# One trunk layer: gated linear recurrence, sliding-window attention, squared-ReLU feed-forward

A Trainium2 kernel in Tile, and a series of changes to it. Each change is traced through the code, then its result is given.

The kernel unrolls one stream of weight chunks into ticks. The sync queue loads the first four chunks into the `start` pool and each later chunk into `raws`, the scalar and vector engines split it into `hi` and `lo` parts, and the tensor engine accumulates each chunk's 16 contraction slices in PSUM tiles. In every tick any load and the `split_hi` and `split_lo` calls come first, then the evacuations in `due`, then the weight matmuls, then the steps registered with `at_post`, then those registered with `at_pe`. These side steps compute the gated recurrence in four groups of two heads, the attention pairs and the normalisations between the weight matmuls. Pools that open and close reuse memory between phases, and Tile derives the semaphores from the order in which the code reads and writes each tile.

## The inputs

The reference program's inputs, by name, type and shape:

~~~text
x: float32 [1, 256, 2048]
norm_mix: float32 [1, 2048]
w_in: float32 [1, 2048, 9472]
lb_logits: float32 [1, 1024]
hg_norm: float32 [1, 128]
q_norm: float32 [1, 64]
k_norm: float32 [1, 64]
sinks: float32 [1, 16]
w_hg_out: float32 [1, 1024, 2048]
w_at_out: float32 [1, 1024, 2048]
w_out: float32 [1, 2048, 2048]
norm_ffn: float32 [1, 2048]
w_up: float32 [1, 2048, 8192]
w_down: float32 [1, 8192, 2048]
~~~

## The kernel

This version passes the check below.

~~~python
import math
from contextlib import ExitStack
import numpy as np
import concourse.bass as bass
import concourse.tile as tile
from concourse import mybir
from concourse._compat import with_exitstack
F32 = mybir.dt.float32
F32R = mybir.dt.float32r
I32 = mybir.dt.int32
AF = mybir.ActivationFunctionType
ALU = mybir.AluOpType
AX = mybir.AxisListType
PSUM = bass.MemoryType.PSUM
P = 128
T = 256
D = 2048
KT = D // P
EPS = 1e-6
HG_HEADS = 8
AT_HEADS = 16
CHUNK = 64
D_FF = 8192
LN2 = math.log(2.0)
N_IN = 74
N_UP = D_FF // P
N_DOWN = 2 * KT * 2
C_ID, C_DIST, C_MASK = 0, 128, 512
R_D, R_ONES, R_BLK = 0, 512, 640
C_W = 640
R_W = 768
P_NM, P_NF, P_LB, P_HGN, P_QN, P_KN, P_SINK = 0, 16, 32, 40, 41, 42, 43
P_W = 59
@with_exitstack
def trunk_kernel(
    ctx: ExitStack,
    tc: tile.TileContext,
    x: bass.AP,
    par: bass.AP,
    cst: bass.AP,
    csr: bass.AP,
    w_in: bass.AP,
    w_mix: bass.AP,
    w_out: bass.AP,
    w_up: bass.AP,
    w_down: bass.AP,
    out: bass.AP,
):
    nc = tc.nc
    ctx.enter_context(tc.manual_schedule())
    base = ctx.enter_context(tc.tile_pool(name="base", bufs=1))
    raws = ctx.enter_context(tc.tile_pool(name="raws", bufs=4))
    split = ctx.enter_context(tc.tile_pool(name="split", bufs=4))
    ev = ctx.enter_context(tc.tile_pool(name="ev", bufs=2))
    psm = ctx.enter_context(tc.tile_pool(name="psm", bufs=4, space=PSUM))
    pss = ctx.enter_context(tc.tile_pool(name="pss", bufs=4, space=PSUM))
    chunks = (
        [w_in[i] for i in range(N_IN)]
        + [w_mix[i] for i in range(KT)]
        + [w_out[i] for i in range(KT)]
        + [w_up[i] for i in range(N_UP // 2)]
        + [w_down[i] for i in range(N_DOWN // 2)]
        + [w_up[i] for i in range(N_UP // 2, N_UP)]
        + [w_down[i] for i in range(N_DOWN // 2, N_DOWN)]
    )
    S_MIX = N_IN
    S_OUT = S_MIX + KT
    S_FF = S_OUT + KT
    S_END = len(chunks)
    AHEAD = 3
    N_START = 4
    T_START = 10
    START_LEAD = 4
    params = base.tile([P, P_W], F32, name="params")
    consts = base.tile([P, C_W], F32, name="consts")
    cr = base.tile([P, R_W], F32R, name="cr")
    rstd = base.tile([P, T], F32, name="rstd")
    lb = base.tile([P, HG_HEADS], F32, name="lb")
    omlb = base.tile([P, HG_HEADS], F32, name="omlb")
    kn8 = base.tile([P, 1], F32, name="kn8")
    ident = consts[:, C_ID : C_ID + P]
    cum = (cr[:, R_D : R_D + 384], cr[:, R_D + P : R_D + P + 384])
    ones = cr[:, R_ONES : R_ONES + P]
    blk64 = cr[:, R_BLK : R_BLK + P]
    dist = consts[:, C_DIST : C_DIST + 384]
    mask = consts[:, C_MASK : C_MASK + P].bitcast(I32)
    hgn = params[:, P_HGN : P_HGN + 1]
    qng = params[:, P_QN : P_QN + 1]
    kng = params[:, P_KN : P_KN + 1]
    raw_of, hi_of, lo_of = {}, {}, {}
    def load(i):
        if i < S_END:
            raw_of[i] = raws.tile([P, KT, P], F32, tag="raw", name=f"raw{i}")
            nc.sync.dma_start(raw_of[i], chunks[i])
    def split_hi(h):
        i, q = divmod(h, 2)
        if N_START <= i < S_END:
            hi = hi_of[h] = split.tile([P, 8, P], F32R, tag="hi", bufs=4, name=f"hi{h}")
            nc.scalar.copy(hi, raw_of[i][:, 8 * q : 8 * q + 8, :])
    def split_lo(h):
        i, q = divmod(h, 2)
        if N_START <= i < S_END:
            lo = lo_of[h] = split.tile([P, 8, P], F32R, tag="lo", bufs=3, name=f"lo{h}")
            nc.vector.tensor_sub(lo, raw_of[i][:, 8 * q : 8 * q + 8, :], hi_of[h].bitcast(F32))
    def split_act(dst, src, slot_hi=0, slot_lo=1, eng=None):
        if eng is None:
            nc.scalar.copy(dst[..., slot_hi, :], src)
        else:
            eng.tensor_copy(dst[..., slot_hi, :], src)
        nc.vector.tensor_sub(dst[..., slot_lo, :], src, dst[..., slot_hi, :].bitcast(F32))
    def mm_part(ps, act, k0, hi, lo, first, last):
        n = hi.shape[1]
        for k in range(n):
            nc.tensor.matmul(
                ps,
                lhsT=hi[:, k, :],
                rhs=act[:, k0 + k, :, :].rearrange("p a t -> p (a t)"),
                start=(first and k == 0),
                stop=False,
            )
            nc.tensor.matmul(
                ps[:, T : 2 * T],
                lhsT=lo[:, k, :],
                rhs=act[:, k0 + k, 0, :],
                start=False,
                stop=(last and k == n - 1),
            )
    def psum_main(i):
        return psm.tile([P, 2 * T], F32, tag="mm", name=f"mm{i}")
    def psum_side(n):
        return pss.tile([P, 512], F32, tag="sd", name=n)
    def total(ps, n):
        t = ev.tile([P, T], F32, tag="t", name=f"t{n}")
        s = ev.tile([P, T], F32, tag="s", bufs=3, name=f"s{n}")
        nc.scalar.copy(t, ps[:, T : 2 * T])
        nc.vector.tensor_add(s, ps[:, 0:T], t)
        return s
    def mean_eps(ps, n, v):
        nc.vector.tensor_scalar(v, ps, 1.0 / n, EPS, ALU.mult, ALU.add)
        return v
    def rsqrt_start(v, new, name):
        r, t = new(f"r_{name}"), new(f"t_{name}")
        nc.scalar.activation(r, v, AF.Ln)
        nc.scalar.activation(r, r, AF.Exp, scale=-0.5)
        nc.scalar.activation(t, r, AF.Square)
        return v, r, t
    def rsqrt_finish(v, r, t):
        nc.vector.scalar_tensor_tensor(t, t, -0.5, v, ALU.mult, ALU.mult)
        nc.vector.scalar_tensor_tensor(r, t, 1.5, r, ALU.add, ALU.mult)
        return r
    pools = {}
    def open_pool(name, bufs):
        st = ExitStack()
        pools[name] = (st, st.enter_context(tc.tile_pool(name=name, bufs=bufs)))
        return pools[name][1]
    def close_pool(name):
        pools.pop(name)[0].close()
    pe_side, post = {}, {}
    def at_pe(s, f):
        pe_side.setdefault(s, []).append(f)
    def at_post(s, f):
        post.setdefault(s, []).append(f)
    acts = {}
    def new_act(key, tag):
        acts[key] = base.tile([P, KT, 2, T], F32R, tag=tag, name=key)
        return acts[key]
    hT = new_act("hT", "A")
    xs = base.tile([P, KT, 2, T], F32, tag="C", name="xs")
    xv = xs[:, :, 0, :]
    sqv = xs[:, :, 1, :]
    nc.scalar.preload_act_table(AF.Exp)
    nc.scalar.dma_start(params, par)
    ap_pool = open_pool("aq", 1)
    aqz = ap_pool.tile([P, 8, T], F32, name="aqz")
    akz = ap_pool.tile([P, T], F32, name="akz")
    avz = ap_pool.tile([P, T], F32, name="avz")
    avt = ap_pool.tile([P, 2, P], F32, name="avt")
    start = open_pool("start", 6)
    cr0 = aqz[:, 0:3, :].rearrange("p j t -> p (j t)")
    raw0 = [start.tile([P, KT, P], F32, bufs=1, name=f"raw{i}") for i in range(N_START)]
    def load_x(lo, hi):
        nc.sync.dma_start(xv[:, lo:hi, :], x[:, lo:hi, :])
    def load_w(i, q):
        nc.sync.dma_start(raw0[i][:, 4 * q : 4 * q + 4, :], chunks[i][:, 4 * q : 4 * q + 4, :])
    load_x(0, 1)
    load_w(0, 0)
    load_x(1, 4)
    for i in range(1, N_START):
        load_w(i, 0)
    for q in range(1, 4):
        load_x(4 * q, 4 * q + 4)
        for i in range(N_START):
            load_w(i, q)
    load(N_START)
    load(N_START + 1)
    nc.sync.dma_start(cr0, csr)
    nc.sync.dma_start(consts, cst)
    load(N_START + 2)
    def x_part(lo, hi):
        for k in range(lo, hi):
            g = params[:, P_NM + k : P_NM + k + 1]
            nc.scalar.activation(hT[:, k, 0, :], xv[:, k, :], AF.Copy, scale=g)
            nc.vector.scalar_tensor_tensor(
                hT[:, k, 1, :], xv[:, k, :], g, hT[:, k, 0, :].bitcast(F32), ALU.mult, ALU.subtract
            )
        nc.gpsimd.tensor_mul(sqv[:, lo:hi, :], xv[:, lo:hi, :], xv[:, lo:hi, :])
    units = [(i, q) for q in range(4) for i in range(N_START)]
    start_w = {}
    def start_split(n):
        if n >= len(units):
            return
        i, q = units[n]
        if i == 0 and q > 0:
            x_part(4 * q, 4 * q + 4)
            nc.gpsimd.tensor_add(sqv[:, 0:4, :], sqv[:, 0:4, :], sqv[:, 4 * q : 4 * q + 4, :])
        src = raw0[i][:, 4 * q : 4 * q + 4, :]
        hi = start.tile([P, 4, P], F32R, tag="shi", name=f"shi{n}")
        lo = start.tile([P, 4, P], F32R, tag="slo", name=f"slo{n}")
        nc.scalar.copy(hi, src)
        nc.vector.tensor_sub(lo, src, hi.bitcast(F32))
        start_w[n] = hi, lo
    x_part(0, 1)
    start_split(0)
    x_part(1, 4)
    for n in range(1, START_LEAD):
        start_split(n)
    def fold_squares():
        for n in (2, 1):
            nc.gpsimd.tensor_add(sqv[:, 0:n, :], sqv[:, 0:n, :], sqv[:, n : 2 * n, :])
    def constants():
        nc.vector.tensor_copy(cr, cr0)
        nc.vector.tensor_scalar(kn8, kng, 0.125, None, ALU.mult)
    def lower_bounds():
        logit = params[:, P_LB : P_LB + HG_HEADS]
        nc.vector.tensor_sub(lb, logit, logit)
        nc.scalar.activation(lb, lb, AF.Exp)
        nc.scalar.preload_act_table(AF.Sqrt)
        nc.vector.reciprocal(omlb, lb)
        nc.vector.tensor_mul(lb, lb, omlb)
        nc.vector.tensor_sub(lb, lb, lb)
        nc.vector.tensor_scalar(omlb, lb, -1.0, 1.0, ALU.mult, ALU.add)
    def sums(ps, lhsT, hi, lo):
        nc.tensor.matmul(ps, lhsT=lhsT, rhs=hi, start=True, stop=False)
        nc.tensor.matmul(ps, lhsT=lhsT, rhs=lo, start=False, stop=True)
    def rstd_tile(src, name):
        box = {}
        def parts():
            box["p"] = ev.tile([P, 2, T], F32R, tag="q", bufs=1, name=f"q_{name}")
            split_act(box["p"], src())
        def pe():
            box["ps"] = psum_side(f"ms_{name}")
            sums(box["ps"][:, 0:T], ones, box["p"][:, 0, :], box["p"][:, 1, :])
        def fin():
            v = ev.tile([P, T], F32, tag="t", name=f"v_{name}")
            r = ev.tile([P, T], F32, tag="s", bufs=3, name=f"r_{name}")
            nc.vector.tensor_scalar(v, box["ps"][:, 0:T], 1.0 / D, EPS, ALU.mult, ALU.add)
            nc.scalar.activation(r, v, AF.Sqrt)
            nc.vector.reciprocal(rstd, r)
            nc.vector.tensor_mul(r, rstd, rstd)
            nc.vector.tensor_mul(r, r, v)
            nc.vector.tensor_scalar(r, r, -0.5, 1.5, ALU.mult, ALU.add)
            nc.vector.tensor_mul(rstd, rstd, r)
        return parts, pe, fin
    parts, pe, fin = rstd_tile(lambda: sqv[:, 0, :], "1")
    at_post(2, lower_bounds)
    at_post(8, constants)
    at_post(6, fold_squares)
    at_post(8, parts)
    at_pe(8, pe)
    at_post(9, fin)
    evac = {}
    def evac_z(ps, n, dst):
        s = total(ps, n)
        nc.gpsimd.tensor_mul(dst, s, rstd)
    hg = {}
    def to_hgrn():
        close_pool("start")
        hg["pool"] = hp = open_pool("hg", 1)
        hg["aT"] = [hp.tile([P, 4, P], F32, name=f"aT{i}") for i in range(2)]
        for t in hg["aT"]:
            nc.gpsimd.memset(t, 0.0)
    def group(g):
        b = 8 * g
        H = (2 * g, 2 * g + 1)
        st = {}
        def g2(n):
            return hg["pool"].tile([P, 2, T], F32, tag="g2", bufs=9, name=f"{n}_{g}")
        def g2r(n):
            return hg["pool"].tile([P, 4, P], F32R, tag="g2", bufs=9, name=f"{n}_{g}")
        def zt():
            if "z" not in st:
                st["z"] = hg["pool"].tile([P, 6, T], F32, tag="z", bufs=2, name=f"z_{g}")
            return st["z"]
        def vt():
            if "vT" not in st:
                st["vT"] = hg["pool"].tile([P, 2, T], F32, tag="vT", name=f"vT_{g}")
            return st["vT"]
        for j in range(6):
            evac[b + j] = [(1, 0, lambda ps, n, j=j: evac_z(ps, n, zt()[:, j, :]))]
        for j in range(2):
            evac[b + 6 + j] = [(1, 0, lambda ps, n, j=j: evac_z(ps, n, vt()[:, j, :]))]
        def post_sig():
            z = zt()
            sg = st["sg"] = hg["pool"].tile([P, 4, T], F32, tag="sg", name=f"sg_{g}")
            nc.scalar.activation(z[:, 0:2, :], z[:, 0:2, :], AF.Sigmoid)
            nc.scalar.activation(sg, z[:, 2:6, :], AF.Sigmoid)
        def post_fg():
            z = zt()
            for i, h in enumerate(H):
                nc.vector.tensor_scalar(
                    z[:, i, :], z[:, i, :], omlb[:, h : h + 1], lb[:, h : h + 1], ALU.mult, ALU.add
                )
            small = st["small"] = hg["pool"].tile([P, 2, T], I32, tag="g2", bufs=9, name=f"small_{g}")
            nc.vector.tensor_scalar(small, z[:, 0:2, :], 2.0**-60, None, ALU.is_lt)
        def post_ln():
            fg = zt()[:, 0:2, :]
            lf, lfb = g2("lf"), g2("lfb")
            nc.scalar.activation(lfb, fg, AF.Ln, scale=2.0**62)
            nc.scalar.activation(lf, fg, AF.Ln)
            nc.scalar.preload_act_table_set("natural_log_exp_and_others")
            st.update(lf=lf, lfb=lfb)
        def post_guard():
            z = zt()
            nc.gpsimd.tensor_scalar(st["lfb"], st["lfb"], -62.0 * LN2, None, ALU.add)
            kf = st["kf"] = g2("kf")
            nc.gpsimd.tensor_scalar(kf, z[:, 0:2, :], -1.0, 1.0, ALU.mult, ALU.add)
            nc.gpsimd.tensor_mul(z[:, 2:6, :], z[:, 2:6, :], st["sg"])
        def post_pick():
            nc.vector.copy_predicated(st["lf"], st["small"], st["lfb"])
        def pe7():
            ps = psum_side(f"lfT_{g}")
            for t in range(2):
                for i in range(2):
                    nc.tensor.transpose(
                        ps[:, (2 * t + i) * P : (2 * t + i + 1) * P], st["lf"][:, i, t * P : (t + 1) * P], ident
                    )
            st["ps7"] = ps
        def post7():
            hi, lo = g2r("lfh"), g2r("lfl")
            ps = st["ps7"].rearrange("p (a b) -> p a b", a=4)
            nc.scalar.copy(hi, ps)
            nc.vector.tensor_sub(lo, ps, hi.bitcast(F32))
            st.update(lfh=hi, lfl=lo)
        def pe8():
            st["ps8"] = {}
            for t in range(2):
                for i in range(2):
                    ps = psum_side(f"cum_{g}_{t}{i}")
                    for n, w in enumerate((st["lfh"], st["lfl"])):
                        nc.tensor.matmul(
                            ps[:, 0:384], lhsT=w[:, 2 * t + i, :], rhs=cum[t], start=(n == 0), stop=(n == 1)
                        )
                    st["ps8"][t, i] = ps
        def post8(t):
            e, en = st["e"], st["en"]
            for i in range(2):
                ps = st["ps8"][t, i]
                nc.scalar.activation(e[:, i, t * 384 : (t + 1) * 384], ps[:, 0:384], AF.Exp)
                r = slice(P * (1 - t), P * (2 - t))
                nc.scalar.activation(en[:, i, t * P : (t + 1) * P], ps[:, r], AF.Exp, scale=-1.0)
        def post8a():
            st["e"] = hg["pool"].tile([P, 2, 768], F32, tag="e", name=f"e_{g}")
            st["en"] = g2("en")
            post8(0)
        def post8b():
            post8(1)
        def pe9():
            ps = psum_side(f"vtr_{g}")
            for t in range(2):
                for i in range(2):
                    nc.tensor.transpose(
                        ps[:, (2 * t + i) * P : (2 * t + i + 1) * P], st["vT"][:, i, t * P : (t + 1) * P], ident
                    )
            st["ps9"] = ps
        def post9():
            e, z, kf = st["e"], zt(), st["kf"]
            by_tile = "p i (t c) -> p i t c"
            own = e[:, :, P : P + 512].rearrange(by_tile, t=2)
            q4 = z[:, 2:4, :].rearrange(by_tile, t=2)
            k4 = kf.rearrange(by_tile, t=2)
            qq, kk = g2("qq"), g2("kk")
            cross, carry = g2("cross"), g2("carry")
            x4 = cross.rearrange("p a (i t c) -> p a i t c", i=2, t=2)
            y4 = carry.rearrange("p a (i c) -> p a i c", i=2)
            nc.vector.tensor_mul(qq.rearrange(by_tile, t=2), own[:, :, :, 0:P], q4)
            nc.gpsimd.tensor_mul(y4[:, 0], e[:, :, 0:P], kf[:, :, 0:P])
            nc.vector.tensor_mul(kk, kf, st["en"])
            nc.gpsimd.tensor_mul(x4[:, 1], own[:, :, :, 192:256], k4[:, :, :, 0:64])
            nc.vector.tensor_mul(x4[:, 0], own[:, :, :, 128:192], q4[:, :, :, 64:P])
            nc.gpsimd.tensor_mul(y4[:, 1], e[:, :, 640:768], z[:, 2:4, P:T])
            vtok = g2("vtok")
            nc.scalar.copy(vtok.rearrange("p i t -> p (i t)"), st["ps9"])
            st.update(qq=qq, kk=kk, x4=x4, y4=y4, vtok=vtok.rearrange("p i (t c) -> p (i t) c", t=2))
        def pe10():
            psk = psum_side(f"kst_{g}")
            psa = psum_side(f"a_{g}")
            x4, y4 = st["x4"], st["y4"]
            for t in range(2):
                for i in range(2):
                    o = (2 * t + i) * P
                    tok = slice(t * P, (t + 1) * P)
                    nc.tensor.matmul(
                        psa[:, o : o + P], lhsT=st["kk"][:, i, tok], rhs=st["qq"][:, i, tok], start=True, stop=True
                    )
                    nc.tensor.matmul(
                        psa[0:CHUNK, o + CHUNK : o + P], lhsT=x4[:, 1, i, t, :], rhs=x4[:, 0, i, t, :], start=True, stop=True
                    )
            for i in range(2):
                nc.tensor.transpose(psk[:, i * P : (i + 1) * P], y4[:, 0, i, :], ident)
            st.update(psk=psk, psa=psa)
        def post10():
            aT = hg["aT"][g % 2]
            kst = st["kst"] = hg["pool"].tile([P, 2, P], F32, tag="kst", name=f"kst_{g}")
            nc.scalar.copy(kst, st["psk"][:, 0:T].rearrange("p (n c) -> p n c", n=2))
            nc.vector.copy_predicated(
                aT, mask.unsqueeze(1).broadcast_to([P, 4, P]), st["psa"].rearrange("p (n c) -> p n c", n=4)
            )
            st["aT"] = aT
        def pe11():
            ps = st["psS"] = psum_side(f"kv_{g}")
            for i in range(2):
                nc.tensor.matmul(
                    ps[:, i * P : (i + 1) * P], lhsT=st["kst"][:, i, :], rhs=st["vtok"][:, i, :], start=True, stop=True
                )
        def post11():
            S = st["S"] = hg["pool"].tile([P, 2, P], F32, tag="S", name=f"S_{g}")
            nc.scalar.copy(S, st["psS"][:, 0:T].rearrange("p (n c) -> p n c", n=2))
        def pe12():
            ps = psum_side(f"o_{g}")
            for i in range(2):
                for t in range(2):
                    o = i * T + t * P
                    nc.tensor.matmul(
                        ps[:, o : o + P],
                        lhsT=st["vtok"][:, 2 * t + i, :],
                        rhs=st["aT"][:, 2 * t + i, :],
                        start=True,
                        stop=t == 0,
                    )
                nc.tensor.matmul(ps[:, o : o + P], lhsT=st["S"][:, i, :], rhs=st["y4"][:, 1, i, :], start=False, stop=True)
            st["pso"] = ps
        def post12():
            o = st["o"] = hg["pool"].tile([P, 2, T], F32, tag="o", name=f"o_{g}")
            sq = st["sq"] = g2("osq")
            hi = st["sqh"] = g2r("osqh")
            ps = st["pso"].rearrange("p (i t) -> p i t", i=2)
            nc.scalar.activation(hi.rearrange("p n c -> p (n c)"), st["pso"], AF.Square)
            nc.vector.tensor_copy(o, ps)
            nc.gpsimd.tensor_mul(sq, o, o)
            nc.gpsimd.tensor_mul(o, o, zt()[:, 4:6, :])
        def post12b():
            lo = st["sql"] = g2r("osql")
            flat = "p i t -> p (i t)"
            nc.vector.tensor_sub(
                lo.rearrange("p n c -> p (n c)"),
                st["sq"].rearrange(flat),
                st["sqh"].rearrange("p n c -> p (n c)").bitcast(F32),
            )
        def pe13():
            ps = psum_side(f"oms_{g}")
            sums(ps, ones, *(st[n].rearrange("p n c -> p (n c)") for n in ("sqh", "sql")))
            st["psn"] = ps
        def post13():
            st["v"] = mean_eps(st["psn"].rearrange("p (i t) -> p i t", i=2), P, g2("ov"))
        def post13b():
            st["r"] = rsqrt_start(st["v"], g2, f"o{g}")
        def post14():
            o = st["o"]
            r = rsqrt_finish(*st["r"])
            nc.vector.scalar_tensor_tensor(o, o, hgn, r, ALU.mult, ALU.mult)
        def post15():
            split_act(acts["oact"][:, 2 * g : 2 * g + 2], st["o"])
        for kind, off, f in (
            (at_post, 13, post_sig),
            (at_post, 14, post_fg),
            (at_post, 15, post_ln),
            (at_post, 16, post_guard),
            (at_post, 17, post_pick),
            (at_pe, 18, pe7),
            (at_post, 19, post7),
            (at_pe, 20, pe8),
            (at_post, 21, post8a),
            (at_post, 22, post8b),
            (at_pe, 22, pe9),
            (at_post, 23, post9),
            (at_pe, 25, pe10),
            (at_post, 26, post10),
            (at_pe, 27, pe11),
            (at_post, 28, post11),
            (at_pe, 30, pe12),
            (at_post, 31, post12),
            (at_post, 32, post12b),
            (at_pe, 33, pe13),
            (at_post, 34, post13),
            (at_post, 35, post13b),
            (at_post, 36, post14),
            (at_post, 37, post15),
        ):
            kind(16 * g + off + (g == 0), f)
    for g in range(4):
        group(g)
    gp = {}
    def to_gates():
        close_pool("hg")
        gp["gates"] = open_pool("gates", 1)
        gp["g"] = gp["gates"].tile([P, 32, T], F32, name="gates_t")
        gp["at"] = open_pool("at", 2)
        gp["kd"] = gp["at"].tile([P, 2, 2, T], F32R, bufs=1, name="kd")
    S_AK, S_AV, S_AQ, S_G = 32, 33, 34, 42
    T_GATES = 91
    evac[S_AK] = [(1, 0, lambda ps, n: evac_z(ps, n, akz))]
    evac[S_AV] = [(1, 0, lambda ps, n: evac_z(ps, n, avz))]
    for j in range(8):
        evac[S_AQ + j] = [(1, 0, lambda ps, n, j=j: evac_z(ps, n, aqz[:, j, :]))]
    def avpe():
        gp["avps"] = psum_side("avps")
        for t in range(2):
            nc.tensor.transpose(gp["avps"][:, t * P : (t + 1) * P], avz[:, t * P : (t + 1) * P], ident)
    def avpost():
        nc.scalar.copy(avt, gp["avps"][:, 0:T].rearrange("p (t d) -> p t d", t=2))
    at_pe(2 * S_AV + 4, avpe)
    at_post(2 * S_AV + 5, avpost)
    def qknorm(s, z, gain, n, name):
        st = {}
        def new(m, dt=F32):
            return hg["pool"].tile([P, 512], dt, tag="g2", bufs=9, name=m)[:, 0:n]
        def a():
            sq, hi = st["sq"], st["hi"] = new(f"nq_{name}"), new(f"nh_{name}", F32R)
            nc.scalar.activation(hi, z, AF.Square)
            nc.gpsimd.tensor_mul(sq, z, z)
        def a2():
            st["lo"] = new(f"nl_{name}", F32R)
            nc.vector.tensor_sub(st["lo"], st["sq"], st["hi"].bitcast(F32))
        def b():
            st["ps"] = psum_side(f"nps_{name}")
            sums(st["ps"][:, 0:n], blk64, st["hi"], st["lo"])
        def c():
            st["v"] = mean_eps(st["ps"][:, 0:n], 64, new(f"nv_{name}"))
        def c2():
            st["r"] = rsqrt_start(st["v"], new, f"n{name}")
        def d():
            r = rsqrt_finish(*st["r"])
            nc.vector.scalar_tensor_tensor(z, z, gain, r, ALU.mult, ALU.mult)
        at_post(s, a)
        at_post(s + 1, a2)
        at_pe(s + 2, b)
        at_post(s + 3, c)
        at_post(s + 4, c2)
        at_post(s + 5, d)
    halves = (slice(0, 64), slice(64, P))
    def stack_k():
        kd = gp["kd"]
        for n, own in enumerate(halves):
            for r in halves:
                nc.scalar.copy(kd[r, n, 0, :], akz[own, :])
        for n, own in enumerate(halves):
            for r in halves:
                nc.vector.tensor_sub(kd[r, n, 1, :], akz[own, :], kd[own, n, 0, :].bitcast(F32))
    qs = {}
    def stack_q(j):
        t = qs[j] = gp["at"].tile([P, 2, T], F32R, tag="qs", bufs=3, name=f"qs_{j}")
        for n, own in enumerate(halves):
            nc.scalar.copy(t[own, n, :], aqz[own, j, :])
        for n, own in enumerate(halves):
            nc.vector.tensor_sub(t[halves[1 - n], n, :], aqz[own, j, :], t[own, n, :].bitcast(F32))
    qknorm(68, akz, kn8, T, "k")
    at_post(T_GATES, stack_k)
    for j, t in enumerate((74, 78, 82, 85)):
        qknorm(t, aqz[:, 2 * j : 2 * j + 2, :].rearrange("p j t -> p (j t)"), qng, 512, f"q{j}")
    def pair(j, s):
        st = {}
        heads = (j, j + 8)
        def pool():
            return gp["at"]
        def a():
            st["ps"] = []
            for n in range(2):
                ps = psum_side(f"s_{j}_{n}")
                kd = gp["kd"]
                for m in range(2):
                    nc.tensor.matmul(
                        ps[:, P : P + T], lhsT=qs[j][:, n, P:T], rhs=kd[:, n, m, :], start=m == 0, stop=m == 1
                    )
                for m in range(2):
                    nc.tensor.matmul(
                        ps[:, 0:P], lhsT=qs[j][:, n, 0:P], rhs=kd[:, n, m, 0:P], start=m == 0, stop=m == 1
                    )
                st["ps"].append(ps)
        def a2():
            sc = pool().tile([P, 2, 384], F32, tag="sc", name=f"sc_{j}")
            mx = pool().tile([P, 2, 2], F32, tag="mx", name=f"mx_{j}")
            for n, h in enumerate(heads):
                nc.vector.scalar_tensor_tensor(
                    sc[:, n, :],
                    dist,
                    float(np.float32(2.0 ** (-8.0 * (h + 1.0) / AT_HEADS))),
                    st["ps"][n][:, 0:384],
                    ALU.mult,
                    ALU.add,
                )
            nc.vector.tensor_reduce(mx[:, :, 0:1], sc[:, :, 0:P], AX.X, ALU.max)
            nc.vector.tensor_reduce(mx[:, :, 1:2], sc[:, :, P:384], AX.X, ALU.max)
            for n, h in enumerate(heads):
                nc.vector.tensor_scalar(
                    mx[:, n, :], mx[:, n, :], params[:, P_SINK + h : P_SINK + h + 1], -1.0, ALU.max, ALU.mult
                )
            st.update(sc=sc, mx=mx)
        def b():
            sc, mx = st["sc"], st["mx"]
            sm = pool().tile([P, 2, 2], F32, tag="sm", name=f"sm_{j}")
            es = pool().tile([P, 2, 2], F32, tag="es", name=f"es_{j}")
            for n, h in enumerate(heads):
                for q, sl in enumerate((slice(0, P), slice(P, 384))):
                    nc.scalar.activation(
                        sc[:, n, sl], sc[:, n, sl], AF.Exp, bias=mx[:, n, q : q + 1], accum_out=sm[:, n, q : q + 1]
                    )
                nc.scalar.activation(es[:, n, :], mx[:, n, :], AF.Exp, bias=params[:, P_SINK + h : P_SINK + h + 1])
            st.update(sm=sm, es=es)
        def b2():
            sc, sm = st["sc"], st["sm"]
            nc.vector.tensor_add(sm, sm, st["es"])
            nc.vector.reciprocal(sm, sm)
            for n in range(2):
                nc.gpsimd.tensor_scalar(sc[:, n, 0:P], sc[:, n, 0:P], sm[:, n, 0:1], None, ALU.mult)
                nc.scalar.activation(sc[:, n, P:384], sc[:, n, P:384], AF.Copy, scale=sm[:, n, 1:2])
        def c():
            st["pt"] = []
            for n in range(2):
                ps = psum_side(f"pt_{j}_{n}")
                for m in range(3):
                    nc.tensor.transpose(
                        ps[:, m * P : (m + 1) * P], st["sc"][:, n, m * P : (m + 1) * P], ident
                    )
                st["pt"].append(ps)
        def c2():
            pT = pool().tile([P, 2, 384], F32, tag="pT", bufs=1, name=f"pT_{j}")
            nc.scalar.copy(pT[:, 0, :], st["pt"][0][:, 0:384])
            nc.vector.tensor_copy(pT[:, 1, :], st["pt"][1][:, 0:384])
            st["pT"] = pT
        def d():
            ps = psum_side(f"po_{j}")
            for n in range(2):
                r = slice(64 * n, 64 * n + 64)
                nc.tensor.matmul(ps[r, 0:T], lhsT=avt[:, 0, r], rhs=st["pT"][:, n, 0:T], start=True, stop=False)
            for n in range(2):
                r = slice(64 * n, 64 * n + 64)
                nc.tensor.matmul(ps[r, P:T], lhsT=avt[:, 1, r], rhs=st["pT"][:, n, T:384], start=False, stop=True)
            st["po"] = ps
        def d2():
            split_act(acts["oact"][:, 8 + j], st["po"][:, 0:T])
        at_post(s - 1, lambda: stack_q(j))
        at_pe(s, a)
        at_post(s + 1, a2)
        at_post(s + 2, b)
        at_post(s + 3, b2)
        at_pe(s + 5, c)
        at_post(s + 6, c2)
        at_pe(s + 8, d)
        at_post(s + 9, d2)
    for j in range(8):
        pair(j, 93 + 6 * j)
    S_SIG = 73
    def evac_gate(ps, n):
        i = n - S_G
        dst = gp["g"][:, i, :]
        evac_z(ps, n, dst)
        if n >= S_SIG:
            nc.scalar.activation(dst, dst, AF.Sigmoid)
    for i in range(32):
        evac[S_G + i] = [(1, 0, evac_gate)]
    def sig_batch(lo, hi):
        v = gp["g"][:, lo:hi, :]
        nc.scalar.activation(v, v, AF.Sigmoid)
    nb = S_SIG - S_G
    at_post(2 * S_SIG, lambda: close_pool("at"))
    for q in range(4):
        lo, hi = nb * q // 4, nb * (q + 1) // 4
        at_post(2 * S_SIG + q, lambda lo=lo, hi=hi: sig_batch(lo, hi))
    def evac_mix(j):
        y = {}
        def branch(b):
            def f(ps, n):
                y[b] = total(ps, f"{n}_{b}")
                nc.gpsimd.tensor_mul(y[b], y[b], gp["g"][:, 16 * b + j, :])
                if b:
                    nc.gpsimd.tensor_add(y[0], y[0], y[1])
            return f
        return [(0, 0, branch(0)), (1, 0, branch(1)), (1, 1, lambda ps, n: split_act(acts["mixT"][:, j], y[0]))]
    for j in range(KT):
        evac[S_MIX + j] = evac_mix(j)
    def open_ff():
        close_pool("gates")
        close_pool("aq")
        p = open_pool("ff", 1)
        gp["x2"] = p.tile([P, KT, T], F32, name="x2")
        acts["h2"] = p.tile([P, KT, 2, T], F32R, name="h2")
        gp["acc"] = p.tile([P, T], F32, name="acc")
        gp["sq"] = p.tile([P, T], F32, name="sqt")
        for q in range(4):
            nc.sync.dma_start(gp["x2"][:, 4 * q : 4 * q + 4, :], x[:, 4 * q : 4 * q + 4, :])
    def add_out(ps, j):
        xj = gp["x2"][:, j, :]
        nc.vector.tensor_add(xj, xj, ps[:, T : 2 * T])
        nc.vector.tensor_add(xj, xj, ps[:, 0:T])
    def next_act(j):
        xj = gp["x2"][:, j, :]
        g = params[:, P_NF + j : P_NF + j + 1]
        h2 = acts["h2"]
        nc.scalar.activation(h2[:, j, 0, :], xj, AF.Copy, scale=g)
        nc.vector.scalar_tensor_tensor(
            h2[:, j, 1, :], xj, g, h2[:, j, 0, :].bitcast(F32), ALU.mult, ALU.subtract
        )
        if j == 0:
            nc.gpsimd.tensor_mul(gp["acc"], xj, xj)
        else:
            nc.gpsimd.tensor_mul(gp["sq"], xj, xj)
            nc.gpsimd.tensor_add(gp["acc"], gp["acc"], gp["sq"])
    for j in range(KT):
        evac[S_OUT + j] = [
            (1, 0, lambda ps, n, j=j: add_out(ps, j)),
            (1, 1, lambda ps, n, j=j: next_act(j)),
        ]
    parts, pe, fin = rstd_tile(lambda: gp["acc"], "2")
    at_post(2 * S_FF + 1, parts)
    at_pe(2 * S_FF + 1, pe)
    at_post(2 * S_FF + 2, fin)
    def evac_up(k):
        box = {}
        def f(ps, n):
            box["s"] = s = total(ps, n)
            nc.vector.scalar_tensor_tensor(s, s, 0.0, rstd, ALU.max, ALU.mult)
        def q(ps, n):
            nc.scalar.activation(box["s"], box["s"], AF.Square)
            split_act(acts[f"u{k // 16}"][:, k % 16], box["s"], eng=nc.gpsimd)
        return [(1, 0, f), (1, 1, q)]
    def evac_down(j, half):
        def f(ps, n):
            add_out(ps, j)
            if half == 1:
                nc.sync.dma_start(out[:, j, :], gp["x2"][:, j, :])
        return [(1, 0, f)]
    jobs = []
    for i in range(N_IN):
        jobs.append(("one", lambda: hT, evac[i]))
    for i in range(KT):
        jobs.append(("mix", lambda: acts["oact"], evac[S_MIX + i]))
    for i in range(KT):
        jobs.append(("one", lambda: acts["mixT"], evac[S_OUT + i]))
    for half in range(2):
        for k in range(32):
            jobs.append(("one", lambda: acts["h2"], evac_up(k)))
        for j in range(KT):
            jobs.append(("d0", lambda: acts["u0"], None))
            jobs.append(("d1", lambda: acts["u1"], evac_down(j, half)))
    assert len(jobs) == S_END
    fresh = {8: [("oact", "C")], S_MIX + 1: [("mixT", "A")], S_FF + 1: [("u0", "A"), ("u1", "C")]}
    due = {}
    def finish(ef, half, tick, ps, i):
        for which, delay, f in ef or ():
            if which == half:
                due.setdefault(tick + delay, []).append(lambda f=f: f(ps, i))
    ps = None
    start_ps = []
    for tick in range(2 * S_END + 2):
        i, odd = divmod(tick, 2)
        if not odd:
            if i >= N_START:
                load(i + AHEAD)
            for key, tag in fresh.get(i, ()):
                new_act(key, tag)
        if tick == 2 * N_START:
            to_hgrn()
        if tick == T_GATES:
            to_gates()
        if tick == 2 * S_OUT + 1:
            open_ff()
        split_hi(tick + 3)
        split_lo(tick + 2)
        for f in due.pop(tick, ()):
            f()
        if i < N_START:
            for n in (2 * tick, 2 * tick + 1):
                j, q = units[n]
                if q == 0:
                    start_ps.append(psum_main(j) if j < 2 else psum_side(f"mm{j}"))
                mm_part(start_ps[j], hT, 4 * q, *start_w.pop(n), q == 0, q == 3)
                start_split(n + START_LEAD)
                if q == 3:
                    finish(jobs[j][2], 1, T_START + j // 2, start_ps[j], j)
        elif i < S_END:
            kind, act, ef = jobs[i]
            if kind == "mix" or (kind != "d1" and not odd):
                ps = psum_main(tick)
            first = kind == "mix" or (kind != "d1" and not odd)
            last = kind == "mix" or (kind != "d0" and odd == 1)
            mm_part(ps, act(), 8 * odd, hi_of.pop(tick), lo_of.pop(tick), first, last)
            t0 = tick + 1 + 2 * (i == S_FF)
            if i < N_START + 4:
                t0 = max(t0, T_START + i // 2)
            if i >= S_G:
                t0 = max(t0, T_GATES + i - S_G)
            finish(ef, odd, t0, ps, i)
        for f in post.get(tick, []):
            f()
        for f in pe_side.get(tick, []):
            f()
    close_pool("ff")
_PROGRAM_INPUTS = ("xT", "par", "cst", "csr", "w_in_t", "w_mix_t", "w_out_t", "w_up_t", "w_down_t")
def _constants():
    c = np.zeros((P, C_W), np.float32)
    r = np.zeros((P, R_W), np.float32)
    i = np.arange(P)
    s, q = i[:, None], i[None, :]
    same = (s // CHUNK) == (q // CHUNK)
    ref = same & (s % CHUNK <= CHUNK // 2 - 1)
    neg = np.float32(-3.0e38)
    own = np.where(s >= q, -(s - q), neg)
    prev = np.where(q > s, -(s + P - q), neg)
    c[:, C_ID : C_ID + P] = np.eye(P, dtype=np.float32)
    c[:, C_DIST : C_DIST + P] = own
    c[:, C_DIST + P : C_DIST + 2 * P] = prev
    c[:, C_DIST + 2 * P : C_DIST + 3 * P] = own
    c[:, C_MASK : C_MASK + P] = s <= q
    r[:, R_D : R_D + P] = s > q
    r[:, R_D + P : R_D + 2 * P] = (same & (s <= q)).astype(np.float32) - ref
    r[:, R_D + 256 : R_D + 320] = (same & (s <= q))[:, CHUNK:]
    r[:, R_D + 320 : R_D + 384] = (same & (s > q))[:, :CHUNK]
    r[:, R_D + 384 : R_D + 512] = s <= q
    r[:, R_ONES : R_ONES + P] = 1.0
    r[:, R_BLK : R_BLK + P] = same
    return c, r
def _tiles(w):
    k, f = w.shape
    return np.ascontiguousarray(w.reshape(k // P, P, f // P, P).transpose(2, 1, 0, 3))
def _layout(inputs):
    g = {n: np.asarray(v) for n, v in inputs.items()}
    x = g["x"].reshape(T, D)
    xT = np.ascontiguousarray(x.reshape(T, KT, P).transpose(2, 1, 0))
    par = np.empty((P, P_W), np.float32)
    par[:, P_NM : P_NM + KT] = g["norm_mix"].reshape(KT, P).T
    par[:, P_NF : P_NF + KT] = g["norm_ffn"].reshape(KT, P).T
    par[:, P_LB : P_LB + HG_HEADS] = g["lb_logits"].reshape(HG_HEADS, P).T
    par[:, P_HGN] = g["hg_norm"].reshape(P)
    par[:, P_QN] = np.tile(g["q_norm"].reshape(64), 2)
    par[:, P_KN] = np.tile(g["k_norm"].reshape(64), 2)
    par[:, P_SINK : P_SINK + AT_HEADS] = g["sinks"].reshape(1, AT_HEADS)
    perm = np.concatenate(
        [np.concatenate([np.arange(64 * j, 64 * j + 64), np.arange(64 * (j + 8), 64 * (j + 8) + 64)]) for j in range(8)]
    )
    o_q, o_f, o_i, o_g, o_aq, o_ak, o_av, o_hg = 0, 1024, 2048, 3072, 4096, 5120, 5248, 5376
    order = []
    for gr in range(4):
        for o in (o_f, o_q, o_g, o_i):
            order.append(np.arange(o + 256 * gr, o + 256 * gr + 256))
    order.append(np.arange(o_ak, o_ak + 128))
    order.append(np.arange(o_av, o_av + 128))
    order.append(o_aq + perm)
    order.append(np.arange(o_hg, o_hg + 4096))
    order = np.concatenate(order)
    w_in_t = _tiles(g["w_in"].reshape(D, -1)[:, order])
    w_mix = np.concatenate([g["w_hg_out"].reshape(1024, D), g["w_at_out"].reshape(1024, D)[perm]], axis=0)
    w_down = g["w_down"].reshape(2, 2, KT, P, KT, P)
    w_down_t = np.ascontiguousarray(w_down.transpose(0, 4, 1, 3, 2, 5)).reshape(N_DOWN, P, KT, P)
    cst, csr = _constants()
    return {
        "xT": xT,
        "par": par,
        "cst": cst,
        "csr": csr,
        "w_in_t": w_in_t,
        "w_mix_t": _tiles(w_mix),
        "w_out_t": _tiles(g["w_out"].reshape(D, D)),
        "w_up_t": _tiles(g["w_up"].reshape(D, D_FF)),
        "w_down_t": w_down_t,
    }
def kernel(**inputs):
    import concourse.bacc as _bacc
    from concourse.bass_utils import run_bass_kernel_spmd as _run
    arrays = _layout(inputs)
    nc = _bacc.Bacc("TRN2", target_bir_lowering=False, num_devices=1)
    args = [
        nc.dram_tensor(n, arrays[n].shape, mybir.dt.from_np(arrays[n].dtype), kind="ExternalInput").ap()
        for n in _PROGRAM_INPUTS
    ]
    out = nc.dram_tensor("outT", (P, KT, T), F32, kind="ExternalOutput").ap()
    with tile.TileContext(nc) as tc:
        trunk_kernel(tc, *args, out)
    r = _run(nc, [arrays], core_ids=[0])
    o = r.results[0]["outT"]
    return np.ascontiguousarray(o.transpose(2, 1, 0)).reshape(1, T, D)
~~~

## The check

Each version is built for the chip and then run in the instruction-level simulator with its race detector on. The run must end, and the outputs must be finite and agree with the reference within bounds. A version can fail by a data race (a PSUM bank conflict among them), a semaphore race, a deadlock, NaN or inf, wrong values, a read of memory that it has not written, or a refusal by the build. The simulator fills memory that was never written with NaN and refuses most reads of bytes that still belong to an earlier tile. Tile gives a tile its slot at its first write; tiles of one tag take their slots in the order in which the code first writes them, while other ready work may be reordered; a deadlock over slots is found when the kernel is built.

## Change 1, to the kernel above

~~~diff
--- before.py
+++ after.py
@@ -398,10 +398,15 @@
             for t in range(2):
                 for i in range(2):
                     o = (2 * t + i) * P
-                    tok = slice(t * P, (t + 1) * P)
-                    nc.tensor.matmul(
-                        psa[:, o : o + P], lhsT=st["kk"][:, i, tok], rhs=st["qq"][:, i, tok], start=True, stop=True
-                    )
+                    for r in range(2):
+                        tok = slice(t * P + r * CHUNK, t * P + (r + 1) * CHUNK)
+                        nc.tensor.matmul(
+                            psa[r * CHUNK : (r + 1) * CHUNK, o + r * CHUNK : o + (r + 1) * CHUNK],
+                            lhsT=st["kk"][:, i, tok],
+                            rhs=st["qq"][:, i, tok],
+                            start=True,
+                            stop=True,
+                        )
                     nc.tensor.matmul(
                         psa[0:CHUNK, o + CHUNK : o + P], lhsT=x4[:, 1, i, t, :], rhs=x4[:, 0, i, t, :], start=True, stop=True
                     )
@@ -412,9 +417,14 @@
             aT = hg["aT"][g % 2]
             kst = st["kst"] = hg["pool"].tile([P, 2, P], F32, tag="kst", name=f"kst_{g}")
             nc.scalar.copy(kst, st["psk"][:, 0:T].rearrange("p (n c) -> p n c", n=2))
-            nc.vector.copy_predicated(
-                aT, mask.unsqueeze(1).broadcast_to([P, 4, P]), st["psa"].rearrange("p (n c) -> p n c", n=4)
-            )
+            psa = st["psa"].rearrange("p (n c) -> p n c", n=4)
+            for r in range(2):
+                rows, cols = slice(r * CHUNK, (r + 1) * CHUNK), slice(r * CHUNK, P)
+                nc.vector.copy_predicated(
+                    aT[rows, :, cols],
+                    mask[rows, cols].unsqueeze(1).broadcast_to([CHUNK, 4, P - r * CHUNK]),
+                    psa[rows, :, cols],
+                )
             st["aT"] = aT
         def pe11():
             ps = st["psS"] = psum_side(f"kv_{g}")
~~~

The change replaces each 128-column score matmul in `pe10` with two 64-by-64 diagonal-block matmuls, and splits the `copy_predicated` in `post10` into one call per row half. Two things are to be checked: whether every element of `psa` that the two calls read has been written by a matmul of `pe10`, and whether the part of `aT` that neither call covers holds zeros when `pe12` reads it.

For each of the four offsets `o`, `pe10` issues three matmuls into `psa`. They write rows 0:64 at columns `o` to `o+64`, rows 64:128 at columns `o+64` to `o+128`, and, from `x4`, rows 0:64 at columns `o+64` to `o+128`. All twelve share one 2 KiB bank and have `start=True`. The Trainium skill's page "PSUM — Partial Sum Buffer" says that such a matmul clears status bits over the bank in the quadrants that it writes and leaves data outside its output alone, so the blocks survive one another. The call with `r` = 0 reads rows 0:64 of all 128 columns per block, and `r` = 1 reads rows 64:128 of columns 64:128. Both reads lie inside the written blocks.

The part that neither call covers is rows 64:128, columns 0:64. `to_hgrn` runs `nc.gpsimd.memset(t, 0.0)` over both whole `aT` tiles, and the two calls leave that corner alone in every group. There `s <= q` is false, so zero is the causal value that `pe12` needs. Masked-off elements inside the covered blocks keep the same zeros.

Verdict: it passes the check.

Result: the version passed the check.

## Change 2, to the kernel above

~~~diff
--- before.py
+++ after.py
@@ -168,7 +168,7 @@
     xs = base.tile([P, KT, 2, T], F32, tag="C", name="xs")
     xv = xs[:, :, 0, :]
     sqv = xs[:, :, 1, :]
-    nc.scalar.preload_act_table(AF.Exp)
+    nc.scalar.preload_act_table(AF.Sqrt)
     nc.scalar.dma_start(params, par)
     ap_pool = open_pool("aq", 1)
     aqz = ap_pool.tile([P, 8, T], F32, name="aqz")
@@ -227,14 +227,12 @@
     def fold_squares():
         for n in (2, 1):
             nc.gpsimd.tensor_add(sqv[:, 0:n, :], sqv[:, 0:n, :], sqv[:, n : 2 * n, :])
-    def constants():
+    def setup_small():
         nc.vector.tensor_copy(cr, cr0)
         nc.vector.tensor_scalar(kn8, kng, 0.125, None, ALU.mult)
-    def lower_bounds():
         logit = params[:, P_LB : P_LB + HG_HEADS]
         nc.vector.tensor_sub(lb, logit, logit)
         nc.scalar.activation(lb, lb, AF.Exp)
-        nc.scalar.preload_act_table(AF.Sqrt)
         nc.vector.reciprocal(omlb, lb)
         nc.vector.tensor_mul(lb, lb, omlb)
         nc.vector.tensor_sub(lb, lb, lb)
@@ -262,8 +260,7 @@
             nc.vector.tensor_mul(rstd, rstd, r)
         return parts, pe, fin
     parts, pe, fin = rstd_tile(lambda: sqv[:, 0, :], "1")
-    at_post(2, lower_bounds)
-    at_post(8, constants)
+    at_post(4, setup_small)
     at_post(6, fold_squares)
     at_post(8, parts)
     at_pe(8, pe)
@@ -496,7 +493,7 @@
             (at_post, 36, post14),
             (at_post, 37, post15),
         ):
-            kind(16 * g + off + (g == 0), f)
+            kind(16 * g + off + (1 if g == 0 and off < 20 else 0), f)
     for g in range(4):
         group(g)
     gp = {}
@@ -786,7 +783,7 @@
                 mm_part(start_ps[j], hT, 4 * q, *start_w.pop(n), q == 0, q == 3)
                 start_split(n + START_LEAD)
                 if q == 3:
-                    finish(jobs[j][2], 1, T_START + j // 2, start_ps[j], j)
+                    finish(jobs[j][2], 1, T_START + j, start_ps[j], j)
         elif i < S_END:
             kind, act, ef = jobs[i]
             if kind == "mix" or (kind != "d1" and not odd):
~~~

The change preloads the `AF.Sqrt` table first, merges `constants` and `lower_bounds` into `setup_small` at tick 4, moves group 0's later steps one tick earlier, and spreads the first four evacuations. Two things are to be checked: whether the DMA into `cr0` can finish without work queued behind `setup_small`, and whether group 0's `z`, `lfh` and `lfl` are written before `post_sig` and `pe8` read them.

The sync queue holds 23 transfers ahead of `nc.sync.dma_start(cr0, csr)`: 21 from `load_x` and `load_w`, then `load(N_START)` and `load(N_START + 1)`. They are first writes into `xs`, into the `start` weight tiles, and into two of the four `raws` slots. `cr0` is the first write into `aqz`. None of these has an earlier reader to wait for. The copy `nc.vector.tensor_copy(cr, cr0)` at tick 4 therefore waits only for a transfer that needs nothing queued behind `setup_small` on the vector or scalar queue.

The first four evacuations fall at ticks 10, 11, 12 and 13. Jobs 4 and 5 finish at ticks 9 and 11, and `max(t0, T_START + i // 2)` puts both evacuations at tick 12. All six columns of `z` are thus written before `post_sig`, which runs at 13 + 1 = 14.

`post7` has offset 19, below 20, so it runs at tick 20, and `pe8` has offset 20 and also runs at tick 20. The tick loop runs its `post` list before its `pe_side` list, so `lfh` and `lfl` are written before `pe8` reads them.

Verdict: it passes the check.

Result: the version passed the check.

## Change 3, on top of change 2

~~~diff
--- before.py
+++ after.py
@@ -493,7 +493,7 @@
             (at_post, 36, post14),
             (at_post, 37, post15),
         ):
-            kind(16 * g + off + (1 if g == 0 and off < 20 else 0), f)
+            kind(16 * g + off + (g == 0), f)
     for g in range(4):
         group(g)
     gp = {}
@@ -793,7 +793,7 @@
             mm_part(ps, act(), 8 * odd, hi_of.pop(tick), lo_of.pop(tick), first, last)
             t0 = tick + 1 + 2 * (i == S_FF)
             if i < N_START + 4:
-                t0 = max(t0, T_START + i // 2)
+                t0 = max(t0, T_START + i)
             if i >= S_G:
                 t0 = max(t0, T_GATES + i - S_G)
             finish(ef, odd, t0, ps, i)
~~~

The change puts all of group 0's steps one tick later again and sets the earliest evacuation of jobs 4 to 7 to `T_START + i`. Two things are to be checked: whether each `psm` slot is evacuated before a later `psum_main` tile needs it, and whether all six columns of group 0's `z` are written by `evac_z` before `post_sig` reads them.

`psm` has four slots. Jobs 0 and 1 take two, and jobs 4 and 5 take the others at ticks 8 and 10. The tiles of jobs 6, 7, 8 and 9, first written at ticks 12, 14, 16 and 18, reuse the slots of jobs 0, 1, 4 and 5. Those are read by evacuations at ticks 10, 11, 14 and 15. The tiles at ticks 20 and 22 follow the evacuations of jobs 6 and 7 at 16 and 17. Every slot is read before it is needed again.

The first four evacuations write columns 0 to 3 of `z` at ticks 10 to 13. With `T_START + i`, job 4 writes column 4 at tick 14 and job 5 writes column 5 at tick 15. `post_sig` runs at 13 + 1 = 14, and its second activation reads `z[:, 2:6, :]`.

Column 5 is therefore read one tick before its only producer is issued. The `hg` pool was opened directly after `close_pool("start")`, and those bytes still belong to a weight tile of `start`. A chip would turn them into a wrong output gate in `sg`.

Verdict: it reads memory that it has not written, or goes out of bounds.

Result: the version read memory that it had not written, or went out of bounds.

~~~text
RuntimeError: Attempt to read data for sbuf tensor z_0_457 (id: 76) accessed memory that's potentially conflicting with
  - raw1_97 (line 180, id: 20)
~~~

## Change 4, on top of change 2

~~~diff
--- before.py
+++ after.py
@@ -493,7 +493,7 @@
             (at_post, 36, post14),
             (at_post, 37, post15),
         ):
-            kind(16 * g + off + (1 if g == 0 and off < 20 else 0), f)
+            kind(16 * g + off + (g == 0), f)
     for g in range(4):
         group(g)
     gp = {}
@@ -783,7 +783,7 @@
                 mm_part(start_ps[j], hT, 4 * q, *start_w.pop(n), q == 0, q == 3)
                 start_split(n + START_LEAD)
                 if q == 3:
-                    finish(jobs[j][2], 1, T_START + j, start_ps[j], j)
+                    finish(jobs[j][2], 1, T_START + j // 2, start_ps[j], j)
         elif i < S_END:
             kind, act, ef = jobs[i]
             if kind == "mix" or (kind != "d1" and not odd):
~~~

The change puts all of group 0's steps one tick later again and evacuates the first four jobs two per tick from `T_START`. Two things are to be checked: whether `rstd` is final and the `t` and `s` slots can be freed when those evacuations are issued, and whether the nine `g2` slots serve group 0's shifted steps and group 1's in their first-write order.

`fin` is registered with `at_post(9, fin)`, and the first four jobs are evacuated at ticks 10, 10, 11 and 11, so the last write of `rstd` precedes each `evac_z`. Tag `t` has two slots and `s` has three. `fin` takes one of each for `v` and `r`, and its own vector instructions are their last readers. Each `total` frees its `t` at `tensor_add`, and `evac_z` frees its `s` at the gpsimd multiply. Every slot thus waits only for instructions that stand earlier in the code.

Group 0 first writes `small` at tick 15, `lfb` and `lf` at 16, `kf` at 17, `lfh` and `lfl` at 20, and `en` at 22. At tick 24 it holds `kf`, `en`, `qq`, `kk`, `cross`, `carry` and `vtok`, which is seven. Group 1 first writes a `g2` tile at tick 30, when only `carry` and `vtok` of group 0 are left, and `pe12` releases them at 31. The overlap peaks at tick 33 with group 0's `osq`, `osqh`, `osql` and group 1's `small`, `lf`, `lfb`, `kf`: seven of nine slots.

Verdict: it passes the check.

Result: the version passed the check.

## Change 5, to the kernel above

~~~diff
--- before.py
+++ after.py
@@ -234,7 +234,6 @@
         logit = params[:, P_LB : P_LB + HG_HEADS]
         nc.vector.tensor_sub(lb, logit, logit)
         nc.scalar.activation(lb, lb, AF.Exp)
-        nc.scalar.preload_act_table(AF.Sqrt)
         nc.vector.reciprocal(omlb, lb)
         nc.vector.tensor_mul(lb, lb, omlb)
         nc.vector.tensor_sub(lb, lb, lb)
~~~

The change removes `preload_act_table(AF.Sqrt)` from `lower_bounds` and leaves the instructions around it in place. Two things are to be checked: whether the `AF.Sqrt` activation in `fin` runs with a table set that holds its function, and whether `lb` holds its finished `AF.Exp` result when `reciprocal` reads it without the preload between them.

After the `AF.Exp` on `lb` at tick 2, the scalar engine issues copies for `start_split`, `x_part`, `split_hi` and `parts`, and then `nc.scalar.activation(r, v, AF.Sqrt)` in `fin` at tick 9. The Trainium skill's page "ScalarE: Activation LUTs" says that copy is in every table set, and that a pass of the compiler back end puts a load before every activation that needs one. The copies are served by whichever set is active, and the `AF.Sqrt` gets its own load. The removed line decided only where that load stood.

`lb` passes from `tensor_sub` on the vector engine to the in-place `AF.Exp` on the scalar engine, and then to `nc.vector.reciprocal(omlb, lb)`. The removed instruction took a function name and had no operand on `lb`. The order comes from the tile itself: `reciprocal` reads what the activation wrote on another engine, so Tile makes it wait for that write. It reads exp(0) = 1, and `lb` ends as 0 and `omlb` as 1.

Verdict: it passes the check.

Result: the version passed the check.

## Change 6, to the kernel above

~~~diff
--- before.py
+++ after.py
@@ -821,11 +821,6 @@
     c[:, C_DIST + P : C_DIST + 2 * P] = prev
     c[:, C_DIST + 2 * P : C_DIST + 3 * P] = own
     c[:, C_MASK : C_MASK + P] = s <= q
-    r[:, R_D : R_D + P] = s > q
-    r[:, R_D + P : R_D + 2 * P] = (same & (s <= q)).astype(np.float32) - ref
-    r[:, R_D + 256 : R_D + 320] = (same & (s <= q))[:, CHUNK:]
-    r[:, R_D + 320 : R_D + 384] = (same & (s > q))[:, :CHUNK]
-    r[:, R_D + 384 : R_D + 512] = s <= q
     r[:, R_ONES : R_ONES + P] = 1.0
     r[:, R_BLK : R_BLK + P] = same
     return c, r
~~~

The change removes from `_constants` the five assignments that fill the `R_D` columns of `r`, and keeps the `R_ONES` and `R_BLK` columns. Two things are to be checked: whether the columns of `cr` that `cum` names hold the sums' coefficients that `pe8` multiplies by, and whether `e` and `en` from `post8` carry the decays that `post9` applies to queries and keys.

`_constants` creates `r` with `np.zeros((P, R_W), np.float32)` and now fills only columns 512:640 (`R_ONES`) and 640:768 (`R_BLK`). This array reaches `cr` through `cr0` and `nc.vector.tensor_copy(cr, cr0)`. The two entries of `cum` are columns 0:384 and 128:512 of `cr`, all below 512. Every coefficient in `rhs=cum[t]` is therefore 0, and `pe8` produces 0 in all of `ps[:, 0:384]` whatever finite values `lfh` and `lfl` hold.

`post8` takes the exponential of these zeros, so all 768 columns of `e` and all of `en` are 1. In `post9`, `qq` becomes the plain query and `kk` the plain `kf`, and the products in `cross` and `carry` lose their factors too. A key at token s < q should be weighted by the product of the forget gates after s up to q. Those gates are sigmoids below 1, yet each weight is now 1.

`mask` still keeps the sums causal and all numbers stay finite. The normalisation in `post14` rescales a head's vector but cannot restore the mix of tokens, so the outputs are wrong.

Verdict: it gives wrong values.

Result: the version gave wrong values.

~~~text
output 0 (1, 256, 2048): relative error 3.653e-01 (under 2e-2 is asked for); farthest at (0, 144, 1041): -3.528142213821411 for -0.9613635540008545
~~~
